# A change to a kernel

A Trainium2 kernel in Tile for eight cores. Each change is traced through the code before it is run; then its result is given, and at the end why.

## The inputs

From the reference program:

~~~python
D_MODEL = 1024
BATCH = 1
SEQ = 256
DEPTH = 2
N_A_LAYERS = DEPTH // 2
N_B_LAYERS = DEPTH - N_A_LAYERS
PLE_DIM = 256
NORM_EPS = 1e-6
GDN_HEADS = 8
GDN_HEAD_DIM = 128
GDN_KEY_DIM = GDN_HEADS * GDN_HEAD_DIM
GDN_VALUE_DIM = GDN_HEADS * GDN_HEAD_DIM
GDN_CONV = 4
GDN_CHUNK = 64
GDN_QKV_DIM = 2 * GDN_KEY_DIM + GDN_VALUE_DIM
GDN_IN_DIM = GDN_QKV_DIM + GDN_VALUE_DIM + 2 * GDN_HEADS
SB_Q_HEADS = 16
SB_KV_HEADS = 4
SB_GROUP = SB_Q_HEADS // SB_KV_HEADS
SB_HEAD_DIM = 64
SB_BLOCK = 128
MOE_GROUPS = 4
MOE_EXPERTS_PER_GROUP = 8
MOE_N_EXPERTS = MOE_GROUPS * MOE_EXPERTS_PER_GROUP
MOE_TOP_K = 2
MOE_D_EXPERT = 256
kernel_name = "yoco_gdn_stickbreak_hmoe"
~~~

The reference program's inputs, by name, type and shape, before any split over the cores:

~~~text
x: bfloat16 [1, 256, 1024]
p: bfloat16 [2, 1, 256, 256]
attn_norm: bfloat16 [2, 1024]
moe_norm: bfloat16 [2, 1024]
ple_norm: bfloat16 [2, 1024]
gdn_w_in: bfloat16 [1, 1024, 4112]
gdn_conv: bfloat16 [1, 4, 3072]
gdn_a_log: bfloat16 [1, 8]
gdn_dt_bias: bfloat16 [1, 8]
gdn_o_norm: bfloat16 [1, 128]
gdn_w_out: bfloat16 [1, 1024, 1024]
kv_norm: bfloat16 [1024]
w_kv: bfloat16 [1024, 512]
sb_w_q: bfloat16 [1, 1024, 1024]
sb_w_out: bfloat16 [1, 1024, 1024]
moe_w_group: bfloat16 [2, 1024, 4]
moe_b_group: bfloat16 [2, 4]
moe_w_expert: bfloat16 [2, 1024, 32]
moe_b_expert: bfloat16 [2, 32]
moe_w_gate: bfloat16 [2, 4, 8, 1024, 256]
moe_w_up: bfloat16 [2, 4, 8, 1024, 256]
moe_w_down: bfloat16 [2, 4, 8, 256, 1024]
ple_w_gate: bfloat16 [2, 1024, 1024]
ple_w_proj: bfloat16 [2, 256, 1024]
final_norm: bfloat16 [1024]
~~~

## The kernel

This version passes the check below. Parts that the changes do not touch are left out, as marked.

~~~python
import math
import concourse.bass as bass
from concourse import mybir
from concourse.masks import make_identity
BF = mybir.dt.bfloat16
HF = mybir.dt.float16
F32 = mybir.dt.float32
I32 = mybir.dt.int32
AF = mybir.ActivationFunctionType
OP = mybir.AluOpType
AX = mybir.AxisListType
ET = mybir.EngineType
# ... lines 13 to 37 left out
def kernel(tc, ins, outs):
    nc = tc.nc
    V, S, G, T, SY = nc.vector, nc.scalar, nc.gpsimd, nc.tensor, nc.sync
# ... lines 41 to 46 left out
    ):
# ... lines 48 to 50 left out
        def bank(dt=F32):
            n = 512 if dt == F32 else 1024
            return PS.tile([128, n], dt, name="bank", tag="bank", bufs=6)
        def acc_bank():
            return PS.tile([128, 512], F32, name="acc", tag="acc", bufs=2)
# ... lines 56 to 61 left out
        S.dma_start(out=sm1[:], in_=ins["attn_norm"][0].rearrange("(k p) -> k p", p=128))
        w_in = D.tile([128, 4, 8, 128], BF, name="w_in")
        w_ab16 = D.tile([128, 8, 16], BF, name="w_ab16")
        S.dma_start(out=w_ab16[:], in_=wiv[:, :, 4096:4112])
        sc2 = D.tile([128, 2], BF, name="sc2")
        S.dma_start(out=sc2[:, 0:1], in_=ins["gdn_a_log"][0:1, :].broadcast_to([128, 1]))
        S.dma_start(out=sc2[:, 1:2], in_=ins["gdn_dt_bias"][0:1, :].broadcast_to([128, 1]))
# ... lines 69 to 102 left out
        def load_gu(l, js, parts=(0, 1)):
            for j in js:
                for i in parts:
# ... lines 106 to 177 left out
        V.tensor_copy(out=idb[:], in_=idf[:])
        idh = A.tile([128, 128], HF, name="idh")
        V.tensor_copy(out=idh[:], in_=idf[:])
# ... lines 181 to 186 left out
        m3_up = A.tile([128, 384], HF, name="m3_up")
# ... lines 188 to 191 left out
        for t in (m3_up, m3_incl, m3_out):
# ... lines 193 to 195 left out
        negones_h = A.tile([128, 128], HF, name="negones_h")
        V.memset(negones_h[:], -1.0)
        pid_v = V.partition_id()
        def select(dst, src, cmp, fill, cm, step, base=0):
            G.affine_select(
                out=dst,
                in_=src,
# ... lines 203 to 238 left out
        V.tensor_scalar(out=m_lo2[:], in0=m_lo[:], scalar1=NEG, scalar2=None, op0=OP.add)
# ... lines 240 to 244 left out
        def dummy(n, w=512, dst=None):
            p = bank() if dst is None else dst
            for _ in range(n):
                T.matmul(p[:, 0:w], lhsT=warm[:, 0:128], rhs=warm[:, 0:w], start=True, stop=True)
# ... lines 249 to 258 left out
        dummy(5)
# ... lines 260 to 270 left out
        S.activation(out=junk[:, 1], in_=x_sb[:, 1, :], func=AF.Square, accum_out=ss0[:, 1:2])
        psx = [bank(BF) for _ in range(4)]
# ... lines 273 to 276 left out
        V.tensor_copy(out=g0[:], in_=ps[:, 0:8])
# ... lines 278 to 286 left out
        def x_out(k):
            b_, i_ = where[k]
            src = psx[b_][:, i_ * 256 : i_ * 256 + 256]
            if b_ != 2:
                V.tensor_scalar(out=xT[:, k, :], in0=src, scalar1=g0[:, k : k + 1], scalar2=None, op0=OP.mult)
            else:
                S.activation(out=xT[:, k, :], in_=src, func=AF.Copy, scale=g0[:, k : k + 1])
        for k in (0, 1, 4, 2):
            x_out(k)
        V.tensor_scalar(out=ms0[:], in0=ss0[:], scalar1=1.0 / 1024, scalar2=EPS, op0=OP.mult, op1=OP.add)
# ... lines 297 to 300 left out
        V.tensor_copy(out=scf[:], in_=sc2[:])
        dummy(2)
# ... lines 303 to 317 left out
        prr = bank()
        row_bcast(prr, rstd0)
# ... lines 320 to 333 left out
        S.activation(out=nea[:], in_=scf[:, 0:1], func=AF.Exp)
        S.copy(out=rrow0[:], in_=prr[:, 0:256])
# ... lines 336 to 338 left out
        V.tensor_tensor(out=u[:, 0, :].unsqueeze(2), in0=pabv[:, :, bass.ds(pid_v, 1)], in1=rc, op=OP.mult)
# ... lines 340 to 347 left out
        V.tensor_scalar(out=u[:, 0, :], in0=u[:, 0, :], scalar1=scf[:, 1:2], scalar2=None, op0=OP.add)
        V.tensor_scalar(out=u[:, 1, :], in0=u[:, 1, :], scalar1=80.0, scalar2=None, op0=OP.min)
        V.tensor_copy(out=gc[:], in_=ps[:, 0:12])
        au = D.tile([128, 2], F32, name="au")
        S.activation(out=au[:], in_=u[:, 0, :], func=AF.Abs)
        S.activation(out=au[:], in_=au[:], func=AF.Exp, scale=-1.0)
        lu = D.tile([128, 2], F32, name="lu")
        S.activation(out=lu[:], in_=au[:], func=AF.Ln, bias=onest[:], scale=1.0)
        S.preload_act_table_set("exp_and_others")
        bi = D.tile([128, 2], F32, name="bi")
        S.activation(out=bi[:], in_=u[:, 1, :], func=AF.Exp)
        dg = D.tile([128, 12, 128], HF, name="dg")
        def diag(e, s, js=range(4)):
            for j in js:
                i = 4 * s + j
                e.tensor_scalar(out=dg[:, i, :], in0=idh[:], scalar1=gc[:, i : i + 1], scalar2=None, op0=OP.mult)
# ... lines 364 to 382 left out
        V.scalar_tensor_tensor(out=sp[:], in0=u[:, 0, :], scalar=0.0, in1=lu[:], op0=OP.max, op1=OP.add)
        gst = D.tile([128, 2], F32, name="gst")
        V.tensor_scalar(out=gst[:], in0=sp[:], scalar1=nea[:], scalar2=-1.0, op0=OP.mult, op1=OP.mult)
# ... lines 386 to 394 left out
        dummy(1)
# ... lines 396 to 398 left out
        V.tensor_copy(out=cols[:, 0, :], in_=pg[:, 0:2])
        V.tensor_scalar(out=cols[:, 1, :], in0=pg[:, 0:2], scalar1=-1.0, scalar2=None, op0=OP.mult)
        S.activation(out=ksq[:], in_=k2[:], func=AF.Square)
        V.tensor_scalar(out=bi[:], in0=bi[:], scalar1=-1.0, scalar2=-1.0, op0=OP.mult, op1=OP.add)
        def rowmat(dst, cs, masks):
            if masks is not None:
                T.matmul(dst, lhsT=idh[:], rhs=masks, start=True, stop=False)
            for i, c in enumerate(cs):
                T.matmul(
                    dst[:, i * 128 : i * 128 + 128],
# ... lines 409 to 412 left out
                    stop=i == len(cs) - 1,
                )
        pe_i = bank()
        T.matmul(pe_i[:, 0:256], lhsT=idh[:], rhs=m2_in[:], start=True, stop=False)
        pgk = acc_bank()
# ... lines 418 to 421 left out
        for b in range(2):
            S.activation(
                out=e_in[:, b], in_=pe_i[:, b * 128 : b * 128 + 128], func=AF.Exp, bias=cols[:, 0, b : b + 1]
# ... lines 425 to 436 left out
        V.tensor_scalar(out=kn[:], in0=psk[:, 0:2], scalar1=4 * EPS, scalar2=None, op0=OP.add)
        V.reciprocal(out=s2[:], in_=s2[:])
# ... lines 439 to 445 left out
        for b in range(2):
# ... lines 447 to 450 left out
            G.tensor_tensor(out=T1[:, b], in0=B[:, b, 1, :], in1=idh[:], op=OP.add)
        proj(2)
        diag(G, 0)
        for c in (0, 256):
            select(m3_up[:, c : c + 128], zeros_h[:], OP.is_gt, NEG, -1, 1)
# ... lines 456 to 458 left out
        nl_incl = A.tile([128, 128], HF, name="nl_incl")
        select(nl_incl[:], negones_h[:], OP.is_ge, 0.0, 1, -1)
# ... lines 461 to 469 left out
        p1 = [bank() for _ in range(2)]
# ... lines 471 to 475 left out
        S.activation(out=e_out[:, 0:128], in_=pe_o[:, 0:128], func=AF.Exp, bias=cols[:, 0, 0:1])
        S.activation(out=e_out[:, 128:384], in_=pe_o[:, 128:384], func=AF.Exp, bias=cols[:, 0, 1:2])
        rs = D.tile([128, 2], F32, name="rs")
        V.scalar_tensor_tensor(out=rs[:], in0=kq[:], scalar=-0.5, in1=s2[:], op0=OP.mult, op1=OP.mult)
        B4 = D.tile([128, 2, 3, 128], HF, name="B4")
        p1 = [bank() for _ in range(2)]
        pj[0] = acc_bank()
        for b in range(2):
            T.matmul(p1[b][:, 0:128], lhsT=B2[:, b, 1, :], rhs=B2[:, b, 0, :], start=True, stop=True)
            T.matmul(p1[b][:, 128:256], lhsT=B2[:, b, 0, :], rhs=B2[:, b, 1, :], start=True, stop=True)
            T.matmul(p1[b][:, 256:384], lhsT=idh[:], rhs=T1[:, b], start=True, stop=False)
# ... lines 487 to 504 left out
        def l_out(dst, i):
            b = int(i > 0)
            V.scalar_tensor_tensor(
                out=dst, in0=pgi[i], scalar=s2[:, b : b + 1], in1=eo[i], op0=OP.mult, op1=OP.mult
# ... lines 509 to 512 left out
        p1 = [bank() for _ in range(2)]
        conv_v(0)
        for b in range(2):
            T.matmul(p1[b][:, 0:128], lhsT=B4[:, b, 1, :], rhs=B4[:, b, 0, :], start=True, stop=True)
            T.matmul(p1[b][:, 128:256], lhsT=idh[:], rhs=B4[:, b, 2, :], start=True, stop=False)
# ... lines 518 to 543 left out
        p1 = [bank() for _ in range(2)]
        for b in range(2):
            T.matmul(p1[b][:, 0:128], lhsT=idh[:], rhs=B8[:, b, 1, :], start=True, stop=False)
# ... lines 547 to 553 left out
        p1 = [bank() for _ in range(2)]
        py = bank()
# ... lines 556 to 559 left out
        ysl = [slice(0, 128), slice(128, 384)]
# ... lines 561 to 564 left out
        S.copy(out=Y1[:], in_=py[:, 0:384])
        def apply(py, e, y):
            for b in range(2):
                T.matmul(py[:, ysl[b]], lhsT=idh[:], rhs=y[:, ysl[b]], start=True, stop=False)
                T.matmul(py[:, ysl[b]], lhsT=e[b], rhs=y[:, ysl[b]], start=False, stop=True)
        pz_ = acc_bank()
# ... lines 571 to 581 left out
        S.activation(out=ea[:, 0:256], in_=pe_a[:, 0:256], func=AF.Exp, bias=cols[:, 1, 0:1])
        S.activation(out=ea[:, 256:384], in_=pe_a[:, 256:384], func=AF.Exp, bias=cols[:, 1, 1:2])
        p1 = [bank() for _ in range(2)]
        py = bank()
# ... lines 586 to 594 left out
        S.copy(out=Y2[:], in_=py[:, 0:384])
        z_half(0)
        r0h = D.tile([128, 2], F32, name="r0h")
        V.tensor_scalar(out=r0h[:], in0=rstd0[:], scalar1=0.5, scalar2=None, op0=OP.mult)
        ms4 = D.tile([128, 2], F32, name="ms4")
        V.tensor_scalar(out=ms4[:], in0=ms0[:], scalar1=4.0, scalar2=None, op0=OP.mult)
# ... lines 601 to 604 left out
        V.tensor_scalar(out=msq[:], in0=ms0[:], scalar1=512 * EPS, scalar2=None, op0=OP.mult)
# ... lines 606 to 608 left out
        py = bank()
# ... lines 610 to 612 left out
        V.tensor_copy(out=E4[:].rearrange("p b c -> p (b c)"), in_=p1[:, 0:256])
        zth = D.tile([128, 256], F32, name="zth")
        for a in range(2):
            sl = slice(a * 128, a * 128 + 128)
            S.activation(out=zth[:, sl], in_=pz_[:, sl], func=AF.Tanh, scale=r0h[:, a : a + 1])
        apply(py, [E2[:, b, 1] for b in range(2)], Y2)
        S.copy(out=Y3[:], in_=py[:, 0:384])
# ... lines 620 to 622 left out
        at = D.tile([128, 384], HF, name="at")
        V.tensor_tensor(out=at[:], in0=pgq[:, 0:384], in1=ea[:], op=OP.mult)
# ... lines 625 to 627 left out
        py = bank()
# ... lines 629 to 640 left out
        V.scalar_tensor_tensor(out=zg[:], in0=zth[:], scalar=1.0, in1=pz_[:, 0:256], op0=OP.add, op1=OP.mult)
        po = [bank() for _ in range(2)]
        T.matmul(po[0][:, 0:128], lhsT=at[:, 0:128], rhs=X[:, 0:128], start=True, stop=True)
        pm = bank()
        T.matmul(pm[:, 0:128], lhsT=idh[:], rhs=at[:, 128:256], start=True, stop=False)
        T.matmul(pm[:, 0:128], lhsT=X[:, 256:384], rhs=at[:, 256:384], start=False, stop=True)
        MT = D.tile([128, 128], HF, name="MT")
        V.tensor_copy(out=MT[:], in_=pm[:, 0:128])
# ... lines 649 to 654 left out
        pot = [bank(HF) for _ in range(2)]
        def out_sq(a):
# ... lines 657 to 666 left out
            S.activation(out=ro[:, a : a + 1], in_=ro[:, a : a + 1], func=AF.Exp, scale=-0.5)
        onf = D.tile([128, 1], F32, name="onf")
        V.tensor_copy(out=onf[:], in_=onc[:])
        out_sq(0)
        out_sq(1)
        dummy(2)
        for a in range(2):
            sl = slice(a * 128, a * 128 + 128)
# ... lines 675 to 677 left out
            T.transpose(pot[a][:, 0:128], on[:, sl], idh[:])
# ... lines 679 to 683 left out
        V.tensor_copy(out=x_c[:], in_=x_sb[:, :, bass.ds(pid_v * 128, 128)])
# ... lines 685 to 693 left out
        def open_link(dsts):
            cm = tc.collective(replica_groups=GROUPS, shared_outs=[whole(d) for d in dsts], sems=len(dsts))
            cc = cm.__enter__()
            link.append((cm, cc))
# ... lines 698 to 701 left out
        def exchange(moves):
            cc = link[0][1]
            incs = []
            for d, s_, kind, pat in moves:
                sem = links[id(d)]
                incs.append(
# ... lines 708 to 711 left out
            for (d, _, _, _), inc in zip(moves, incs):
# ... lines 713 to 715 left out
        def alltoall(dst, src):
            exchange([(dst, src, "rearrange", "R p S f -> S p R f")])
# ... lines 718 to 725 left out
        def accs_bank():
            return [acc_bank() for _ in range(2)]
        def share_h(accs, gain, name, kfac, loads, during):
# ... lines 729 to 731 left out
            p = [bank() for _ in range(2)]
            for a in range(2):
                sl = slice(a * 128, a * 128 + 128)
# ... lines 735 to 755 left out
            for a in range(2):
                sl = slice(a * 128, a * 128 + 128)
# ... lines 758 to 761 left out
            for a in range(2):
                ss = A.tile([128, 1], F32, name=f"{name}ss{a}", tag=f"sh_ss{a}", bufs=2)
                V.tensor_reduce(out=ss[:], in_=sT[a][:].rearrange("p r t -> p t r"), axis=AX.X, op=OP.add)
                r.append(A.tile([128, 1], F32, name=f"{name}r{a}", tag=f"sh_r{a}", bufs=2))
                G.tensor_tensor(out=r[a][:], in0=ss[:], in1=mhalf[:, 0:1], op=OP.pow)
            return hT, hl, r
        def residual(accs, hl, which=(0, 1)):
            for a in which:
                for i in range(2):
                    T.matmul(
                        accs[a][:, 0:128],
                        lhsT=idh[:],
# ... lines 774 to 785 left out
        def prep():
# ... lines 787 to 795 left out
            S.copy(out=esel[:], in_=idh[0:32, 0:32].unsqueeze(2).broadcast_to([32, 32, SLOTS]))
            V.scalar_tensor_tensor(
                out=u_rank[:], in0=idh[:], scalar=-SHIFT, in1=u_strict[:], op0=OP.mult, op1=OP.add
# ... lines 799 to 805 left out
            dummy(6)
# ... lines 807 to 845 left out
        def moe(acc, l):
# ... lines 847 to 850 left out
            def during(hl):
                S.preload_act_table_set("exp_and_others")
                pps.append(embed(l))
                dummy(3)
# ... lines 855 to 868 left out
            pr = [bank() for _ in range(2)]
# ... lines 870 to 875 left out
            for a in range(2):
# ... lines 877 to 879 left out
                for k in range(8):
                    T.transpose(ps[:, k * 128 : k * 128 + 128], hT[a][:, k, 0:128], idh[:])
# ... lines 882 to 925 left out
            dummy(2)
# ... lines 927 to 930 left out
            dummy(1)
# ... lines 932 to 964 left out
            def one_hot(i):
                src = ph[i][:, 0:512] if staged[i] is None else staged[i][:]
                V.tensor_scalar(
                    out=OH[i][:].rearrange("p r t -> p (r t)"), in0=src, scalar1=slot[:], scalar2=None, op0=OP.is_equal
                )
            staged = [None] * 4
            def stage(i):
                staged[i] = tl([128, 512], HF, f"st{i}")
                S.copy(out=staged[i][:], in_=ph[i][:, 0:512])
            pgx = [bank() for _ in range(4)]
# ... lines 975 to 993 left out
            pgu = [bank() for _ in range(2)]
# ... lines 995 to 1011 left out
            S.activation(out=ed[:], in_=dl[:], func=AF.Exp)
            eg = tl([128, 2, 4], F32, "eg")
            S.activation(out=eg[:], in_=d[:], func=AF.Exp)
# ... lines 1015 to 1034 left out
            pst = [bank(HF) for _ in range(2)]
            for f in range(2):
# ... lines 1037 to 1040 left out
                if f == 1:
# ... lines 1042 to 1051 left out
                    T.transpose(pst[0][:, 0:128], hh[:, 0], idh[:])
                    V.tensor_copy(out=hhT[:, 0], in_=pst[0][:, 0:128])
                V.tensor_tensor(out=hh[:, f], in0=pgu[f][:, 128:256], in1=th[:, f], op=OP.mult)
            ph = accs_bank()
            for i in range(2):
                spread(ph[i], i)
            T.transpose(pst[1][:, 0:128], hh[:, 1], idh[:])
# ... lines 1059 to 1063 left out
            py = [bank() for _ in range(4)]
# ... lines 1065 to 1078 left out
            ph.append(bank())
            spread(ph[2], 2)
            ph.append(bank())
            dummy((2, 1)[l], dst=ph[3])
            spread(ph[3], 3)
            cv = nc.values_load(cnti[0:1, 0:1], min_val=0, max_val=256)
            close_link()
            with tc.If(cv > SLOTS):
# ... lines 1087 to 1094 left out
                pf = acc_bank()
# ... lines 1096 to 1108 left out
                with tc.For_i(1, nr, 1):
# ... lines 1110 to 1120 left out
                    for q in range(4):
                        pf = acc_bank()
# ... lines 1123 to 1133 left out
                    for f in range(2):
                        pf = acc_bank()
# ... lines 1136 to 1150 left out
                    pf = acc_bank()
                    for f in range(2):
                        T.matmul(pf[:, f * 128 : f * 128 + 128], lhsT=hr[:, f], rhs=idh[:], start=True, stop=True)
                    V.tensor_copy(out=hrT[:].rearrange("p f s -> p (f s)"), in_=pf[:, 0:256])
                    pf = acc_bank()
# ... lines 1156 to 1166 left out
                    for q in range(4):
                        pf = acc_bank()
# ... lines 1169 to 1188 left out
                    for i in range(4):
                        pf = acc_bank()
# ... lines 1191 to 1209 left out
                    for a in range(2):
                        sl = slice(a * 128, a * 128 + 128)
# ... lines 1212 to 1218 left out
            for q in range(4):
                h, g = divmod(q, 2)
                dst = yg[h][:, 4 * g : 4 * g + 4, :].rearrange("p s c -> p (s c)")
                if q % 2 == 0:
                    S.activation(out=dst, in_=py[q][:, 0:256], func=AF.Copy, scale=ws[:])
                else:
                    V.tensor_scalar(out=dst, in0=py[q][:, 0:256], scalar1=ws[:], scalar2=None, op0=OP.mult)
                    alltoall(YAh[h], yg[h])
            stage(2)
            gate(yg[0][0:1, 7, 62:64].bitcast(F32))
            if l == 0:
                load_p(1)
                load_gu1(4)
            else:
                load_ple(1)
                SY.dma_start(out=fn_b[:], in_=ins["final_norm"].rearrange("(o n) -> o n", o=1).broadcast_to([128, 128]))
            for i in range(4):
                one_hot(i)
            for a in range(2):
                for r in range(8):
                    T.matmul(
                        acc2[a][:, 0:128],
                        lhsT=YA[:, r, :],
                        rhs=OH[r // 2][:, r % 2, a * 128 : a * 128 + 128],
                        start=False,
                        stop=r == 7,
                    )
            return acc2, e
        o2_all = [L.tile([128, 8, 128], HF, name=f"o2_all{a}") for a in range(2)]
        f_all = [L.tile([128, 8, 128], HF, name=f"f_all{a}") for a in range(2)]
        f_sT = [L.tile([128, 8, 1], F32, name=f"f_sT{a}") for a in range(2)]
        open_link(o_all + share_bufs("m0"))
        allgather([(o_all[a], o_pay[a], ROWS) for a in range(2)])
        gate(o_pay[0][0:1, 0:2].bitcast(F32))
        SY.dma_start(out=w_q[:], in_=rows(ins["sb_w_q"][0]))
        load_kv(0)
        load_router(1)
        prep()
        acc = accs_bank()
        for a in range(2):
            T.matmul(acc[a][:, 0:128], lhsT=x_c[:, a, :], rhs=idb[:], start=True, stop=False)
        for a in range(2):
            for k in range(8):
                T.matmul(acc[a][:, 0:128], lhsT=w_go[:, k, :], rhs=o_all[a][:, k, :], start=False, stop=k == 7)
            dummy(1, 128)
        acc, e = moe(acc, 0)
        def ple_gate(acc, l, e, middle):
            nm_ = f"p{l}"
            def loads():
                if l == 0:
                    SY.dma_start(out=w_so[:], in_=rows(ins["sb_w_out"][0]))
                    load_gu1(9)
            hT, hl, rh = share_h(acc, smT[:, 2 + l : 3 + l], nm_, 4.0, loads, lambda hl: dummy(2))
            th = L.tile([128, 256], HF, name=nm_ + "th", tag="pth")
            m = L.tile([128, 256], HF, name=nm_ + "m", tag="pm")
            pg_ = [bank() for _ in range(2)]
            def z_th(a):
                for k in range(8):
                    T.matmul(
                        pg_[a][:, 0:128], lhsT=hT[a][:, k, 0:128], rhs=w_pg[l][:, k, :], start=k == 0, stop=k == 7
                    )
                sl = slice(a * 128, a * 128 + 128)
                S.activation(out=th[:, sl], in_=pg_[a][:, 0:128], func=AF.Tanh, scale=rh[a][:])
            def half(a):
                sl = slice(a * 128, a * 128 + 128)
                V.tensor_tensor(out=m[:, sl], in0=th[:, sl], in1=e[:, sl], op=OP.mult)
            z_th(0)
            middle(hl)
            z_th(1)
            return m, hl, half
        nxt = []
        def ple0_middle(hl):
            nxt.append(accs_bank())
            residual(nxt[0], hl)
            for a in range(2):
                T.matmul(nxt[0][a][:, 0:128], lhsT=e[:, a * 128 : a * 128 + 128], rhs=idh[:], start=False, stop=False)
            fold_v()
        m, hl, half = ple_gate(acc, 0, e, ple0_middle)
        acc = nxt.pop()
        for a in range(2):
            half(a)
            if a == 1:
                dummy(1)
            T.matmul(acc[a][:, 0:128], lhsT=m[:, a * 128 : a * 128 + 128], rhs=idh[:], start=False, stop=True)
# ... lines 1303 to 1317 stand in the diff
        kT, qT = kq_[:, 0], kq_[:, 1]
        vt = L.tile([128, 2, 64], HF, name="vt")
        def row(a):
            T.matmul(
                prr[a][:, 0:128], lhsT=rstd[a][:].broadcast_to([128, 128]), rhs=idf[:], is_transpose=True, start=True, stop=True
            )
        def drain(a):
            sl = slice(a * 128, a * 128 + 128)
            S.copy(out=rr[:, sl], in_=prr[a][:, 0:128])
            V.tensor_tensor(
                out=kq_[:, :, sl],
                in0=pkq[a][:, 0:256].rearrange("p (i c) -> p i c", i=2),
                in1=rr[:, sl].unsqueeze(1).broadcast_to([128, 2, 128]),
                op=OP.mult,
            )
        for a in range(2):
            for k in range(8):
                T.matmul(
                    pkq[a][:, 0:128],
                    lhsT=w_k2[:, k].rearrange("p i d -> p (i d)"),
                    rhs=hT[a][:, k, 0:128],
                    start=k == 0,
                    stop=k == 7,
                )
            if a == 1:
                row(0)
                row(1)
                drain(0)
# ... lines 1346 to 1404 stand in the diff
            (expz, 0),
            (expz, 1),
            (log1p, 0),
            (log1p, 1),
            (expz, 2),
            (log1p, 2),
            (logits_of, 0),
            (logits_of, 1),
            (weights, 0),
            (weights, 1),
        ):
            step(u_)
        for i in range(2):
            T.matmul(
                po_[0][hp[i], 0:128], lhsT=vt[:, 0, :], rhs=atn[0][:, cs[i]], start=True, stop=True, tile_position=(0, 64 * i)
            )
        logits_of(2)
        V.tensor_copy(out=o2_pay[0][:], in_=po_[0][:, 0:128])
        weights(2)
        for i in range(2):
            for ks_ in range(2):
                T.matmul(
                    po_[1][hp[i], 0:128],
                    lhsT=vt[:, ks_, :],
                    rhs=atn[1 + i][:, cs[ks_]],
                    start=ks_ == 0,
                    stop=ks_ == 1,
                    tile_position=(0, 64 * i),
                )
        V.tensor_copy(out=o2_pay[1][:], in_=po_[1][:, 0:128])
        allgather([(o2_all[a], o2_pay[a], ROWS) for a in range(2)])
        gate(o2_pay[0][0:1, 0:2].bitcast(F32))
        load_gu1(4)
        acc = accs_bank()
        dummy(1)
        for a in range(2):
            residual(acc, hl, (a,))
            if a == 0:
                dummy(1)
            for k in range(8):
                T.matmul(acc[a][:, 0:128], lhsT=w_so[:, k, :], rhs=o2_all[a][:, k, :], start=False, stop=k == 7)
            if a == 0:
                dummy(3)
        acc, e = moe(acc, 1)
        uu = L.tile([128, 256], F32, name="uu")
        pt = []
        def ple1_middle(hl):
            pt.append(bank())
            for a in range(2):
                sl = slice(a * 128, a * 128 + 128)
                for i in range(2):
                    T.matmul(pt[0][:, sl], lhsT=hl[:, i, sl], rhs=idh[:], start=i == 0, stop=i == 1)
            V.tensor_tensor(out=uu[:], in0=pt[0][:, 0:256], in1=e[:], op=OP.add)
        m, hl, half = ple_gate(acc, 1, e, ple1_middle)
        h6 = L.tile([128, 256], F32, name="h6")
        f_pay = [L.tile([128, 128], HF, name=f"f_pay{a}") for a in range(2)]
        f_sp = [L.tile([128, 1], F32, name=f"f_sp{a}") for a in range(2)]
        sqf = L.tile([128, 256], BF, name="sqf")
        ssp = L.tile([128, 2], F32, name="ssp")
        sls = [slice(0, 128), slice(128, 256)]
        def f_out(a):
            V.tensor_tensor(out=f_pay[a][:], in0=h6[:, sls[a]], in1=fn_b[:], op=OP.mult)
        def f_sum(a):
            V.tensor_scalar(
                out=f_sp[a][:],
                in0=ssp[:, a : a + 1],
                scalar1=1.0 / 1024,
                scalar2=EPS / 8,
                op0=OP.mult,
                op1=OP.add,
            )
        def f_sq(a):
            S.activation(out=sqf[:, sls[a]], in_=h6[:, sls[a]], func=AF.Square, accum_out=ssp[:, a : a + 1])
        def f_add(a):
            V.tensor_tensor(out=h6[:, sls[a]], in0=m[:, sls[a]], in1=uu[:, sls[a]], op=OP.add)
        for step, a in (
            (half, 0),
            (f_add, 0),
            (f_sq, 0),
            (f_out, 0),
# ... lines 1485 to 1496 left out
        def f_scale(a):
# ... lines 1498 to 1501 left out
            else:
                S.activation(out=r_, in_=r_, func=AF.Ln)
                S.activation(out=r_, in_=r_, func=AF.Exp, scale=-0.5)
        def f_write(a, lo, hi, on_act):
            src = f_all[a][:, lo:hi, :]
            dst = fo[a][:, lo:hi, :]
            r_ = rf[:, a : a + 1]
            if on_act:
                S.activation(out=dst, in_=src, func=AF.Copy, scale=r_)
            else:
                V.tensor_scalar(out=dst, in0=src, scalar1=r_, scalar2=None, op0=OP.mult)
            (S if on_act else SY).dma_start(
                out=out[0, a * 128 : a * 128 + 128, lo * 128 : hi * 128], in_=dst.rearrange("p r d -> p (r d)")
# ... lines 1515 to 1522 left out
~~~

## The check

Each version is built for the chip and then run in the instruction-level simulator with its race detector on. The run must end, and the outputs must be finite and agree with the reference within bounds. A version can fail by a data race, a semaphore race, a deadlock, NaN or inf, wrong values, a read of memory that it has not written, or a refusal by the build. The simulator fills memory that was never written with NaN and refuses most reads of bytes that still belong to an earlier tile. Tile gives a tile its slot at its first write; tiles of one tag take their slots in the order in which the code first writes them, while other ready work may be reordered; a deadlock over slots is found when the kernel is built.

## Change 1, to the kernel above

~~~diff
--- before.py
+++ after.py
@@ -1303,15 +1303,18 @@
         def at_during(hl):
             S.preload_act_table_set("natural_log_exp_and_others")
             merge_router(1)
-            for i in range(2):
-                T.matmul(pz[i][:, 0:384], lhsT=idh[:], rhs=m3_up[:], start=True, stop=False)
+            for u_ in range(3):
+                T.matmul(pz[u_][:, 0:256], lhsT=idh[:], rhs=masks[u_], start=True, stop=False)
             dummy(2)
         def at_loads():
             load_gu1(37)
-        pz = [bank() for _ in range(2)]
+        m_mm = m3_up[:].rearrange("p (i c) -> p i c", c=128)[:, 0:3:2, :]
+        masks = [m_mm, m3_up[:, 128:384], m3_up[:, 128:384]]
+        pz = [bank() for _ in range(3)]
         hT, hl, rstd = share_h(acc, None, "at", 1.0, at_loads, at_during)
         pkq = [bank() for _ in range(2)]
-        prr = [bank() for _ in range(2)]
+        prr_ = bank()
+        prr = [prr_[:, a * 128 : a * 128 + 128] for a in range(2)]
         pv_ = acc_bank()
         rr = L.tile([128, 256], F32, name="rr")
         kq_ = L.tile([128, 2, 256], HF, name="kqT")
@@ -1346,59 +1349,54 @@
             for k in range(8):
                 T.matmul(pkq[a][:, 128:256], lhsT=w_q2[:, k, :], rhs=hT[a][:, k, 0:128], start=k == 0, stop=k == 7)
         drain(1)
-        for a in range(2):
+        hp = [slice(64 * i, 64 * i + 64) for i in range(2)]
+        lo, hi = slice(0, 128), slice(128, 256)
+        def first(dst, stop):
+            for i in range(2):
+                T.matmul(
+                    dst[:, 128 * i : 128 * i + 128], lhsT=kT[hp[i], lo], rhs=qT[hp[i], lo], start=False, stop=stop and i == 1
+                )
+        def last(dst, i, stop):
+            T.matmul(dst[:, lo], lhsT=kT[hp[i], lo], rhs=qT[hp[i], hi], start=False, stop=False)
+            T.matmul(dst[:, hi], lhsT=kT[hp[i], hi], rhs=qT[hp[i], hi], start=False, stop=stop)
+        def v_half(a):
             for k in range(8):
                 T.matmul(
                     pv_[:, a * 64 : a * 64 + 64], lhsT=hT[a][:, k, 0:128], rhs=w_v2[:, k, :], start=k == 0, stop=k == 7
                 )
-        for a in range(2):
             S.activation(out=vt[:, a, :], in_=pv_[:, a * 64 : a * 64 + 64], func=AF.Copy, scale=rstd[a][:])
-        pr_ = [[bank() for _ in range(2)] for _ in range(2)]
-        hp = [slice(64 * i, 64 * i + 64) for i in range(2)]
+        v_half(0)
+        first(pz[0], True)
+        v_half(1)
         for i in range(2):
-            T.matmul(pr_[0][i][:, 0:128], lhsT=idh[:], rhs=m3_up[:, 0:128], start=True, stop=False)
-        for i in range(2):
-            ph = hp[i]
-            T.matmul(pz[i][:, 0:256], lhsT=kT[ph, 0:128], rhs=qT[ph, :], start=False, stop=False)
-            T.matmul(pz[i][:, 256:384], lhsT=kT[ph, 128:256], rhs=qT[ph, 128:256], start=False, stop=True)
-        for i in range(2):
-            ph = hp[i]
-            T.matmul(pr_[0][i][:, 0:128], lhsT=kT[ph, 0:128], rhs=qT[ph, 0:128], start=False, stop=False)
-        for i in range(2):
-            ph = hp[i]
-            d_ = pr_[1][i]
-            T.matmul(d_[:, 0:256], lhsT=idh[:], rhs=m3_up[:, 128:384], start=True, stop=False)
-            T.matmul(d_[:, 0:128], lhsT=kT[ph, 0:128], rhs=qT[ph, 128:256], start=False, stop=False)
-            T.matmul(d_[:, 128:256], lhsT=kT[ph, 128:256], rhs=qT[ph, 128:256], start=False, stop=False)
+            last(pz[1 + i], i, True)
+        pr_ = [bank() for _ in range(3)]
+        for u_ in range(3):
+            T.matmul(pr_[u_][:, 0:256], lhsT=idh[:], rhs=masks[u_], start=True, stop=False)
+            if u_ == 0:
+                first(pr_[0], False)
+            else:
+                last(pr_[u_], u_ - 1, False)
         po_ = accs_bank()
         dummy(4, dst=po_[1])
         zc = [L.tile([128, 256], F32, name=f"zc{i}") for i in range(3)]
         spz = [L.tile([128, 256], HF, name=f"spz{i}") for i in range(3)]
         atn = [L.tile([128, 256], HF, name=f"atn{i}") for i in range(3)]
         o2_pay = [L.tile([128, 128], HF, name=f"o2_pay{a}") for a in range(2)]
-        cs = [slice(0, 128), slice(128, 256)]
-        parts = [[(i, slice(0, 128), cs[i]) for i in range(2)]] + [
-            [(i, slice(128, 384), slice(0, 256))] for i in range(2)
-        ]
+        cs = [lo, hi]
         def clip(u_):
-            for i, src, dst in parts[u_]:
-                V.tensor_scalar(out=zc[u_][:, dst], in0=pz[i][:, src], scalar1=60.0, scalar2=None, op0=OP.min)
+            V.tensor_scalar(out=zc[u_][:], in0=pz[u_][:, 0:256], scalar1=60.0, scalar2=None, op0=OP.min)
         def expz(u_):
             S.activation(out=zc[u_][:], in_=zc[u_][:], func=AF.Exp)
         def log1p(u_):
             S.activation(out=zc[u_][:], in_=zc[u_][:], func=AF.Ln, bias=1.0, scale=1.0)
         def logits_of(u_):
-            for i, src, dst in parts[u_]:
-                V.tensor_tensor(out=spz[u_][:, dst], in0=pz[i][:, src], in1=zc[u_][:, dst], op=OP.max)
-                p = pr_[int(u_ > 0)][i]
-                n = 256 if u_ else 128
-                T.matmul(p[:, 0:n], lhsT=nl_incl[:], rhs=spz[u_][:, dst], start=False, stop=u_ == 0)
-                if u_:
-                    T.matmul(p[:, 0:128], lhsT=negones_h[:], rhs=spz[u_][:, 128:256], start=False, stop=True)
+            V.tensor_tensor(out=spz[u_][:], in0=pz[u_][:, 0:256], in1=zc[u_][:], op=OP.max)
+            T.matmul(pr_[u_][:, 0:256], lhsT=nl_incl[:], rhs=spz[u_][:], start=False, stop=u_ == 0)
+            if u_:
+                T.matmul(pr_[u_][:, lo], lhsT=negones_h[:], rhs=spz[u_][:, hi], start=False, stop=True)
         def weights(u_):
-            for i, src, dst in parts[u_]:
-                n = 256 if u_ else 128
-                S.activation(out=atn[u_][:, dst], in_=pr_[int(u_ > 0)][i][:, 0:n], func=AF.Exp)
+            S.activation(out=atn[u_][:], in_=pr_[u_][:, 0:256], func=AF.Exp)
         for u_ in range(3):
             clip(u_)
         for step, u_ in (
~~~

### Trace

1. Hunks in order.
- `at_during`: two seeds of 384 columns become three of 256, with `rhs=masks[u_]`.
- `pz`: two tiles of tag `bank` become three; `m_mm` and `masks` are new views of `m3_up`.
- `prr`: two banks become two 128-column views of one bank, `prr_`.
- New `lo`, `hi`, `first`, `last`, `v_half`; the score matmuls are regrouped and `v_half(0)`, `first`, `v_half(1)` interleaved.
- `pr_`: four banks become three, one per unit.
- `clip`, `logits_of`, `weights`: whole 256-column operations, one bank per unit; `parts` is gone.
- No semaphore is named by hand.

2. Mask contents. `m3_up` is 384 wide; `select` fills it at `c in (0, 256)`, so blocks 0 and 2 are triangular. The old code used block 1 for keys lo against queries hi, where no causal mask is needed. `m_mm` takes `[:, 0:3:2, :]`, blocks 0 and 2: [tri, tri]. `m3_up[:, 128:384]` is [block 1, tri]. Unit 0 holds both heads' lo-lo blocks, and units 1 and 2 hold [k lo q hi, k hi q hi]. The masks fit, and `m3_up` is written far earlier.

3. Is `rhs=masks[0]` legal? It is [128, 2, 128] in fp16, 256 moving columns with a step of 256 elements between blocks, against an output of 256 columns. The element counts agree, and 256 is under the 512-column limit. Whether the builder compares the ranks of operands is not visible in the printed lines, and the Trainium skill does not say. A little doubt about a refusal remains.

4. Slots of tag `bank` (6). During `share_h`: `pz` 3, `p` 2, and one `dummy` tile, 6 in all. What `merge_router(1)` takes is left out. After it: `pz` 3, `pkq` 2, `prr_` 1, again 6, with `p` and the dummy tile released. First writes run pkq[0], pkq[1], prr_, in code order. `pr_` then needs three slots: `drain(0)` and `drain(1)` are the last readers of `pkq` and `prr_`, and both precede the `pr_` seeds. None of them needs `pr_`, so no cycle shows here.

5. Tag `acc` (2): `pv_`, then `po_`. `dummy(4, dst=po_[1])` writes one slot first; `po_[0]` comes later. `v_half(1)`'s activation is the last reader of `pv_` and stands before both. That closes the chain.

6. `prr_` shared: `row(0)` writes columns 0:128 and `row(1)` columns 128:256, each with `start=True`. The second start clears bits of the bank but not data, and neither accumulates further. Both have K=128, so they belong to one full-height tile. `S.copy(out=rr[:, sl], in_=prr[a][:, 0:128])` follows, ordered by Tile. The values stand.

7. `v_half`: the activation reads `pv_[:, 0:64]` while `v_half(1)` would write columns 64:128 of that bank. Tile tracks the bank between two engines and serializes them. Group 0 has reached k=7 before group 1's `start`, so the bit clear harms nothing.

8. `first(pz[0], True)`, run by hand.
- i=0: `lhsT=kT[0:64, 0:128]`, `rhs=qT[0:64, 0:128]`, output `pz[0][:, 0:128]`.
- i=1: `lhsT=kT[64:128, 0:128]`, `rhs=qT[64:128, 0:128]`, output `pz[0][:, 128:256]`.

Arithmetically both add onto the seed, whose start covered columns 0:256, and the columns are disjoint. The accumulation bits are therefore correct.

9. Is their order on TensorE enough? The operands start at partitions 0 and 64 with K=64, so the two matmuls sit on different row tiles of one tiling mode. The Trainium skill's page on PSUM states that different row tiles may not access one PSUM bank at the same time, that software must keep them apart, and that two such writes into one bank × quadrant raise a collision. Its TensorE page says that matmuls on distinct row groups run concurrently, with starts about 4 ns apart. In-order start and completion does not separate 128-column streams that overlap.

10. Does anything stand between the two? The loop in `first` issues them back to back with no other engine's result between them: i=1 reads the `lo` columns of `kq_`, already finished by `drain(0)`, and an independent slice. Tile adds only queue order between two TensorE instructions, and that guarantee excepts row tiles. The outputs span all 128 partitions, so every quadrant of the bank is shared; 128 columns is far above the size at which a collision was reported.

11. The removed lines gave each head its own bank: `pz[i][:, 0:256]` with `kT[ph, 0:128]`, and `pr_[0][i][:, 0:128]`. The pair at i=0, 1 could overlap there harmlessly, since heads 0 and 1 never met in a bank. The merge takes that separation away.

12. `first(pr_[0], False)` repeats the pattern: after a K=128 seed, row tile 0 writes columns 0:128 and row tile 64 writes columns 128:256 of one bank. `last(pz[1 + i], i, True)` keeps head 0 in pz[1] and head 1 in pz[2], and `last(pr_[u_], u_ - 1, False)` likewise, so those are safe. The V-output pairs use column tiles (`tile_position=(0, 64 * i)`) on disjoint partitions, which are allowed to share a bank.

13. Rest of the arithmetic. `clip` reads 256 columns of `pz[u_]`, all seeded. `logits_of(0)` applies `nl_incl` to both heads at once; for units 1 and 2 the `negones_h` term adds `spz[hi]` into `lo`, as before. `weights` writes all 256 columns of `atn[u_]`; later uses `atn[0][:, cs[i]]` and `atn[1 + i][:, cs[ks_]]` match this layout. `cs = [lo, hi]` holds the same slices. No wrong value or unwritten read follows from these.

14. Weighing. Masks, slots, bits and layouts hold. The fault is in `first`: two row tiles write one bank with only queue order between them, first in `pz[0]` and again in `pr_[0]`. It is present on every schedule that keeps the pair adjacent. The forecast is a PSUM bank conflict reported as a race. What speaks for a pass is the chance that the checker treats same-engine writes to disjoint columns as ordered; a build refusal of the three-dimensional `rhs` is a smaller possibility.

Verdict before the run: it fails with a data race (chance of passing: 35 in 100).

### Result

The version failed with a data race.

~~~text
concourse.bass_interp.WorkerRaceCondition: Worker process crashed during simulation: 1 (exit code 1), 2 (exit code 1), 3 (exit code 1), 4 (exit code 1), 5 (exit code 1), 6 (exit code 1), 8 (exit code 1)
Worker 1 raised bass_rust.PsumBankConflict: PSUM bank conflict (core 0): PE WRITE(bank_1478) and the earlier PE WRITE(bank_1478) both use PSUM bank 1, partitions 0-31, and nothing orders them: the earlier instruction is PE instruction #966 and engine PE is only synchronized with PE instructions through #932. PSUM collision: two Tensor Engine matmuls from different row tiles (stationary operands at SBUF partitions 0 and 64, tiling mode 64x128) write the same PSUM bank quadrant (partitions 0-127 and 0-127) without ordering. The PE array runs different row tiles of one tiling mode concurrently; o [cut]
Prior Instruction I-1586 :  PE Matmult out=[dt.float32@bank_1478_set:[[512, 128], [1, 128]]] in=[dt.float16@kqT_1537_set+256:[[512, 64], [1, 128]], dt.float16@kqT_1537_set:[[512, 64], [1, 128]]] start_tensor_calc=False stop_tensor_calc=False tile_size=(64, 128) tile_position=(0, 0) ldweights=False  layer=timed_kernel
Current Instruction I-1587 :  PE Matmult out=[dt.float32@bank_1478_set+128:[[512, 128], [1, 128]]] in=[dt.float16@kqT_1537_set+33024:[[512, 64], [1, 128]], dt.float16@kqT_1537_set+32768:[[512, 64], [1, 128]]] start_tensor_calc=False stop_tensor_calc=True tile_size=(64, 128) tile_position=(64, 0) ldweights=False  update:S[PE_88]+=2 layer=timed_kernel
Prior Instruction Traceback:
File "kernel.py", line 1369, in kernel
first(pz[0], True)
File "kernel.py", line 1356, in first
T.matmul(
~~~

## Trying a fix

Steps 8 to 10 found this fault; step 12 names its repeat in `pr_[0]`. I-1586 and I-1587 are the i=0 and i=1 matmuls of `first(pz[0], True)`, at `tile_position` (0, 0) and (64, 0), both into `bank_1478`. The explanatory sentence is cut.

~~~diff
--- before.py
+++ after.py
@@ -1352,9 +1352,10 @@
         hp = [slice(64 * i, 64 * i + 64) for i in range(2)]
         lo, hi = slice(0, 128), slice(128, 256)
+        spz = [L.tile([128, 256], HF, name=f"spz{i}") for i in range(3)]
+        V.memset(spz[0][:], 0.0)
+        for i in range(2):
+            V.tensor_copy(out=spz[0][hp[i], 128 * i : 128 * i + 128], in_=qT[hp[i], lo])
         def first(dst, stop):
-            for i in range(2):
-                T.matmul(
-                    dst[:, 128 * i : 128 * i + 128], lhsT=kT[hp[i], lo], rhs=qT[hp[i], lo], start=False, stop=stop and i == 1
-                )
+            T.matmul(dst[:, 0:256], lhsT=kT[:, lo], rhs=spz[0][:], start=False, stop=stop)
         def last(dst, i, stop):
             T.matmul(dst[:, lo], lhsT=kT[hp[i], lo], rhs=qT[hp[i], hi], start=False, stop=False)
@@ -1381,5 +1382,4 @@
         dummy(4, dst=po_[1])
         zc = [L.tile([128, 256], F32, name=f"zc{i}") for i in range(3)]
-        spz = [L.tile([128, 256], HF, name=f"spz{i}") for i in range(3)]
         atn = [L.tile([128, 256], HF, name=f"atn{i}") for i in range(3)]
         o2_pay = [L.tile([128, 128], HF, name=f"o2_pay{a}") for a in range(2)]
~~~

One full-height matmul computes both heads: the queries form two blocks with zeros in the other head's rows, so no row tiles meet in `pz[0]` or `pr_[0]`. `spz[0]` holds that operand until `logits_of(0)` overwrites it after both reads, which costs no new tile or PSUM slot. The memset precedes the copies on the same bytes and Tile orders them. The remaining risk is a second fault later in the regrouped code, which the crash hid. Chance of passing: 88 in 100.

The patched version passed the check.

The run confirms that the version passes with both calls of `first` patched together; neither call was tested alone, and the patched version was not run on a chip. The patch cures the fault: one full-height matmul replaces each pair of row tiles. It gives up their possible overlap and makes `first` wait for a memset and two copies on VectorE. The merged banks remain, and the printed code shows no other such pair.

## Why change 1 failed

The deciding rule comes from the Trainium skill's page on PSUM: different row tiles may not write one bank at the same time, and software must separate them. The message reports that fault for a bank and quadrant that two row tiles write without ordering. Disjoint columns do not help. Before the change, one bank per head kept the two apart.

A chip would be harmed: that page reports a collision, error 1004, for such a pair at 4 or more fp32 columns per matmul, and each of these writes 128.

The trace in hindsight. Steps 8 to 10 decided it and hold: the two start partitions, the one bank, and queue order as the only tie. The failing run already reached the second matmul of `first(pz[0], True)`, so the build had taken `masks[0]` and found no slot cycle; that settles the doubts of steps 3 and 4. Step 4 rested partly on left-out lines (`merge_router`, the body of `share_h`), and step 2 partly on the left-out lines around `select`. Step 12 named the second pair, `first(pr_[0], False)`; the failing run stopped before it, and the patched version has no such pair, because `first` now issues a single full-height matmul. The patched version keeps the masks, the three `pz` and three `pr_` banks and the shared `prr_`, and its pass agrees with what the trace says of them. Step 11 rightly named the protection in the first kernel.

To carry over. When a change packs per-head matmul outputs into one PSUM tile, check the start partitions of the operands: outputs of different row tiles of one tiling mode that fall on the same quadrants need separate banks, even at disjoint columns, unless something beyond TensorE queue order separates them. A zero-padded operand of full height avoids the row tiles altogether.
